# A change to a kernel

A Trainium2 kernel in raw Bass. Each change is traced through the code before it is run; then its result is given, and at the end why.

## The inputs

From the reference program:

~~~python
D_MODEL = 1024
BATCH = 1
SEQ = 1024
DEPTH = 1
HEAD_DIM = 64
Q_BLOCK = 128
CONV_WIDTH = 3
CONV_CH = 256
DSA_HEADS = 4
IDX_HEADS = 4
IDX_DIM = 64
DSA_TOPK_MAX = 256
FOX_HEADS = 4
SWA_HEADS = 4
SWA_KV_HEADS = 2
WINDOW = 128
N_BRANCH = 4
BRANCH_WIDTH = 256
D_FF = -(-8 * D_MODEL // (3 * 256)) * 256
RMS_EPS = 1e-6
N_MOD = 6
IN_SIZES = (
    CONV_CH, CONV_CH, CONV_CH,
    DSA_HEADS * HEAD_DIM, HEAD_DIM, HEAD_DIM,
    IDX_HEADS * IDX_DIM, IDX_DIM, IDX_HEADS,
    FOX_HEADS * HEAD_DIM, FOX_HEADS * HEAD_DIM, FOX_HEADS * HEAD_DIM, FOX_HEADS,
    SWA_HEADS * HEAD_DIM, SWA_KV_HEADS * HEAD_DIM, SWA_KV_HEADS * HEAD_DIM,
    N_BRANCH * D_MODEL,
)
IN_WIDTH = sum(IN_SIZES)
kernel_name = "hybrid_gated_parallel_mixers"
_drawn_inputs = setup_inputs
def setup_inputs(seed: int = 0) -> dict:
    key = jax.random.key(seed)
    ks = jax.random.split(key, 16)
    nrm = lambda k, shape, s: jax.random.normal(k, shape, jnp.float32) * s
    return {
        "x": nrm(ks[0], (BATCH, SEQ, D_MODEL), 1.0),
        "c": nrm(ks[1], (BATCH, D_MODEL), 1.0),
        "w_ada": nrm(ks[2], (DEPTH, D_MODEL, N_MOD * D_MODEL), 0.5 * D_MODEL ** -0.5),
        "b_ada": nrm(ks[3], (DEPTH, N_MOD * D_MODEL), 0.02),
        "norm_g": 1.0 + nrm(ks[4], (DEPTH, 4, D_MODEL), 0.05),
        "w_in": nrm(ks[5], (DEPTH, D_MODEL, IN_WIDTH), D_MODEL ** -0.5),
        "conv_w": nrm(ks[6], (DEPTH, CONV_WIDTH, CONV_CH), CONV_WIDTH ** -0.5),
        "fox_bias": 2.0 + nrm(ks[7], (DEPTH, FOX_HEADS), 0.5),
        "swa_sinks": nrm(ks[8], (DEPTH, SWA_HEADS), 0.5),
        "w_branch": nrm(ks[9], (DEPTH, N_BRANCH, BRANCH_WIDTH, D_MODEL), BRANCH_WIDTH ** -0.5),
        "w_o": nrm(ks[10], (DEPTH, D_MODEL, D_MODEL), D_MODEL ** -0.5),
        "w_gate": nrm(ks[11], (DEPTH, D_MODEL, D_FF), D_MODEL ** -0.5),
        "w_up": nrm(ks[12], (DEPTH, D_MODEL, D_FF), D_MODEL ** -0.5),
        "w_down": nrm(ks[13], (DEPTH, D_FF, D_MODEL), D_FF ** -0.5),
    }
def setup_inputs(seed=0):
    import zlib
    import numpy as np
    out = dict(_drawn_inputs(seed))
    spreads = {}
    factors = {'fox_bias': 2.905, 'swa_sinks': 8.0}
    for name, (base, spread) in spreads.items():
        noise = np.random.default_rng([zlib.crc32(name.encode()), seed]).standard_normal(out[name].shape)
        drawn = base * np.exp(spread * noise) if base else spread * noise
        out[name] = __import__('jax').numpy.asarray(drawn.astype(out[name].dtype))
    for name, factor in factors.items():
        out[name] = (out[name] * factor).astype(out[name].dtype)
    return out
~~~

## The kernel

This version passes the check below. Parts that the changes do not touch are left out, as marked.

~~~python
from contextlib import ExitStack, contextmanager
import concourse.bass as bass
from concourse import mybir
F32 = mybir.dt.float32
F32R = mybir.dt.float32r
BF16 = mybir.dt.bfloat16
ALU = mybir.AluOpType
ACT = mybir.ActivationFunctionType
P = 128
D = 1024
L = 1024
KT = D // P
TT = L // P
HALF = 512
HD = 64
HEADS = 4
BW = 256
BT = BW // P
FF = -(-8 * D // (3 * 256)) * 256
FT = FF // P
FG = FT // 2
TOPK = min(256, L // 4)
KB0 = TOPK // P
WINDOW = 128
EPS = 1e-6
SCORE_ROUNDS, SWA_ROUNDS = 4, (5, 7)
BIG = 1e30
TAKEN = -3e38
VD, VF, VS, VWI, VFF = 0, 64, 320, 448, 452
VN = 456
T_IDX, T_CONV, T_FOX, T_SWA, T_AFS = 0, 3, 9, 13, 16
T_DSA = T_AFS + 3 * KT
T_GD = T_DSA + 3
T_WO = T_GD + KT
T_WO2 = T_WO + KT
T_FFN = T_WO2 + KT
GT = (KT + BT) * P
FFN_AT = (0, 1, 3, 5)
FFN_AHEAD = ((1,), (2, 3), (4, 5), (6,))
U_FOX, U_SWA, U_DSA = 0, HEADS * TT, HEADS * TT + TT
O_FOX, O_SWA, O_DSA = 0, 2 * TT, 3 * TT
MIX0 = 1
class Order:
    def __init__(self, eng, sem):
        self.eng, self.sem, self.base, self.k = eng, sem, 0, 0
    def mark(self, ins):
        ins.then_inc(self.sem, 1)
        self.k += 1
    def wait(self):
        self.eng.wait_ge(self.sem, self.base + self.k)
    def then_wait(self, ins):
        self.mark(ins)
        self.wait()
    @contextmanager
    def loop(self, n, per):
        start = self.base + self.k
        with self.eng.Fori(0, n) as i:
            self.base, self.k = start + i * per, 0
            yield i
            assert self.k == per, (self.k, per)
        self.base, self.k = start + n * per, 0
def build(nc, x, w_z, w_v, w_gates, w_o, w_ffn, w_ada, cols, rows, per_head, consts, window_bias, distance, out):
    with ExitStack() as ctx:
        def sb(name, shape, dt=F32):
            return ctx.enter_context(nc.sbuf_tensor(name, shape, dt))
        def sem(name):
            return ctx.enter_context(nc.semaphore(name))
# ... lines 68 to 73 left out
        region_a = sb("region_a", [P, 8 * L])
# ... lines 75 to 98 left out
        ps = ctx.enter_context(nc.psum_tensor("ps", [P, 8, HALF], F32))
        ya_dram = nc.dram_tensor("ya_dram", (P, BT, L), F32, kind="Internal").ap()
        mix_dram = nc.dram_tensor("mix_dram", (P, KT, L), F32, kind="Internal").ap()
# ... lines 102 to 118 left out
        y_tok = [region_b[:, at:at + BW], diag[:, :, :].rearrange("p a n -> p (a n)")]
        raw_v = region_b[:, TT * VN:TT * VN + KT * VN]
        ada_raw = [region_b[:, i * D:(i + 1) * D] for i in range(3)]
        ada_sum2 = region_b[:, TT * VN:TT * VN + 4 * D].rearrange("p (c n) -> p c n", c=4)
        x1 = region_b[:, :].rearrange("p (t n) -> p t n", t=8)
        ada_sum1 = region_c[:, :].rearrange("p (c n) -> p c n", c=2)
        forget = ada_sum1
        y_s = region_c[:, :].rearrange("p (c n) -> p c n", c=BT)
        g_row = [region_c[:, 0:L], region_c[:, L:2 * L]]
# ... lines 128 to 131 left out
        def y_hi(buf):
            return y_t[:, buf, 0]
        def y_lo(buf):
            return y_t[:, buf, 1]
        vw = y_t[:, :, :, :, :].rearrange("p a b c n -> p (a b c n)")
        vw_hi_flat, vw_lo_flat = vw[:, 0:KT * VN], vw[:, 4 * L:4 * L + KT * VN]
        vw_hi, vw_lo = (v.rearrange("p (k n) -> p k n", k=KT) for v in (vw_hi_flat, vw_lo_flat))
        vw_half = [slice(i * KT // 2 * VN, (i + 1) * KT // 2 * VN) for i in range(2)]
        ys = [vw[:, i * L:(i + 1) * L] for i in range(8)]
        stacks = {T_IDX: ("q", (ys[0], ys[1]), region_c[:, 0:L]), T_IDX + 1: ("q", (ys[2], ys[3]), region_c[:, L:2 * L]),
# ... lines 142 to 150 left out
        rows_of = [slice(0, HD), slice(HD, P)]
        def lo_halves(T):
            return 2 * sum(t < T for t in stack_order)
        s_pack = sem("s_pack")
        s_rows = sem("s_rows")
        s_xt = [sem(f"s_xt{t}") for t in range(TT)]
        s_x = sem("s_x")
        s_ada = [sem(f"s_ada{i}") for i in range(3)]
        s_ada_used = sem("s_ada_used")
        s_raw = [sem("s_raw0"), sem("s_raw1")]
        s_rawv = sem("s_rawv")
        s_w_hi = sem("s_w_hi")
        s_w_lo = sem("s_w_lo")
        s_vw_hi = sem("s_vw_hi")
        s_vw_lo = sem("s_vw_lo")
        s_silu = sem("s_silu")
        s_mod = sem("s_mod")
        s_root = sem("s_root")
        s_norm = sem("s_norm")
        s_ht = sem("s_ht")
        s_hval = sem("s_hval")
        s_hval_act = sem("s_hval_act")
# ... lines 173 to 214 left out
        s_ot = sem("s_ot")
# ... lines 216 to 222 left out
        s_yf = sem("s_yf")
# ... lines 224 to 234 left out
        def group_of(u):
            kind, b, h = units[u]
            if kind == "fox":
                return O_FOX + h // 2 * TT + b, h % 2 == 0, h % 2 == 1
            if kind == "swa":
                return O_SWA + b, True, True
            return O_DSA + b, h == 0, h == HEADS - 1
        def group_bank(u):
            return ps[:, 2 + group_of(u)[0] % 2, :]
        def group_turned(u, y):
            kind, b, h = units[u]
            src = group_bank(u)[:, BW:2 * BW].rearrange("p (c n) -> p c n", c=BT)
            q = slice(b * P, (b + 1) * P)
            if kind == "fox":
                return y[:, h // 2, q], src[:, 0]
            return y[:, :, q], src
        def window_cols(ap, b):
            v = ap.rearrange("p (h n) -> p h n", h=HEADS)
            return v[:, :, P:2 * P] if b == 0 else v
        def logits_ps(u):
            return ps[:, 4 + 2 * (u % 2):6 + 2 * (u % 2), :].rearrange("p a n -> p (a n)")
        def z_dest(T, half):
            c = slice(half * HALF, (half + 1) * HALF)
            if T < T_FOX:
                return z[:, (0, 1, 2, 3, 0, 2)[T - T_CONV], c], 1.0
            if T < T_AFS:
                return z[:, T - T_SWA, c], HD ** -0.5 if T < T_SWA + 2 else 1.0
            assert False, T
        def wo_place(T):
            dt, half = (T - T_WO) % KT, int(T >= T_WO2)
            return dt, half, 6 * half + dt % 2
        def stack_scale(T):
            return HD ** -0.5 if stacks[T][0] == "q" and T >= T_FOX else 1.0
        def stack_parts(T):
            kind, hi, _ = stacks[T]
            return [(slice(0, P), hi[0])] if kind == "k" else list(zip(rows_of, hi))
        def score_units(n):
            every = [(b, h) for b in range(KB0, TT) for h in range(HEADS)]
            return [(i, *every[i]) for i in range(3 * n, min(3 * n + 3, len(every)))]
        def gate_tiles(T):
            return T_AFS <= T < T_DSA or T_GD <= T < T_WO
        def width(T):
            return GT if gate_tiles(T) else D
# ... lines 278 to 281 left out
        def _(sp):
            sp.dma_start(col_pack[:, :], cols).then_inc(s_pack, 16)
            sp.dma_start(head_pack[:, :], per_head).then_inc(s_pack, 16)
            sp.dma_start(const[:, :, :], consts).then_inc(s_pack, 16)
            def ada_load(n, chunk, k):
                if n >= 3:
                    sp.wait_ge(s_ada_used, n - 2)
                sp.dma_start(ada_raw[n % 3], w_ada[chunk, k]).then_inc(s_ada[n % 3], 16)
            def tile_load(T, src, i=0, step=0):
                if T >= 2:
                    sp.wait_ge(s_w_lo, T - 1 + i * step)
                sp.dma_start(raw[:, T % 2, 0:src.shape[-1]], src).then_inc(s_raw[T % 2], 16)
            def x_load(t):
                sp.dma_start(xs[:, t], x[t * P:(t + 1) * P, :]).then_inc(s_xt[t], 16)
            x_load(0)
            x_load(1)
            for chunk in range(2):
                for k in range(KT):
                    ada_load(chunk * KT + k, chunk, k)
                sp.dma_start(raw_v[:, vw_half[chunk]], w_v[:, vw_half[chunk]]).then_inc(s_rawv, 16)
            for t in range(2, TT):
                x_load(t)
            for T in range(T_AFS):
                tile_load(T, w_z[T])
                if T == T_FOX:
                    for ch in range(BT):
# ... lines 308 to 311 left out
            for j in range(2):
                tile_load(T_AFS + j, w_gates[j])
            sp.wait_ge(s_of, O_SWA)
            sp.wait_ge(s_ya_out, 16 * BT)
            for ch in range(BT):
                sp.dma_start(ya_back[:, ch], ya_dram[:, ch, :]).then_inc(s_ya_in, 16)
            with sp.Fori(0, 3 * KT // 2 - 1) as i:
                for j in range(2):
                    tile_load(T_AFS + 2 + j, w_gates[i * 2 + (2 + j)], i, 2)
            tile_load(T_DSA, w_z[T_AFS])
            tile_load(T_DSA + 1, w_z[T_AFS + 1])
            for dt in range(KT):
                sp.wait_ge(s_mix, MIX0 + 2 * (2 * KT + dt + 1))
                sp.dma_start(mix_dram[:, dt, :], z[:, dt]).then_inc(s_spill, 16)
            sp.dma_start(region_d[:, :], distance).then_inc(s_table, 16)
            tile_load(T_DSA + 2, w_z[T_AFS + 2])
            for j in range(2):
                tile_load(T_GD + j, w_gates[3 * KT + j])
            sp.wait_ge(s_of, O_DSA + TT)
            sp.wait_ge(s_spill, 16 * KT)
            for dt in range(KT):
                sp.dma_start(z[:, dt], mix_dram[:, dt, :]).then_inc(s_refill, 16)
            for k in range(KT):
                for j in range(4):
                    ada_load(2 * KT + 4 * k + j, 2 + j, k)
                T = T_GD + 2 + k
                tile_load(T, w_gates[3 * KT + T - T_GD] if T < T_WO else w_o[T - T_WO])
            sp.wait_ge(s_ada_used, 6 * KT)
            for j in range(2):
                sp.dma_start(ada_raw[1 + j], rows[j:j + 1, :].partition_broadcast(P)).then_inc(s_rows, 16)
                sp.dma_start(g_row[j], rows[2 + j:3 + j, :].partition_broadcast(P)).then_inc(s_rows, 16)
            for dt in range(2, 4):
                tile_load(T_WO + dt, w_o[dt])
            sp.wait_ge(s_mod, 4)
            for t in range(TT):
                sp.dma_start(x1[:, t], x[t * P:(t + 1) * P, :]).then_inc(s_x, 16)
            for T in range(T_WO + 4, T_FFN):
                tile_load(T, w_o[(T - T_WO) % KT])
            with sp.Fori(0, FG) as i:
                for j in range(6):
                    tile_load(T_FFN + j, w_ffn[i * 6 + j], i, 6)
            for t in range(TT):
                sp.wait_ge(s_final, t + 1)
                sp.dma_start(out[t * P:(t + 1) * P, :], x1[:, t]).then_inc(s_out, 16)
            sp.wait_ge(s_out, 16 * TT)
        @block.tensor
        def _(pe):
            def product(o, a_hi, a_lo, m_hi, m_lo, first, last):
                pe.matmul(o, a_hi, m_hi, start=first, stop=False)
                pe.matmul(o, a_hi, m_lo, start=False, stop=False)
                return pe.matmul(o, a_lo, m_hi, start=False, stop=last)
            def tile_half(o, slot, half, k0=0, n=KT, m_hi=h_hi, m_lo=h_lo, ready=None):
                for k in range(n):
                    if ready is not None:
                        pe.wait_ge(ready, k + 1)
                    w = slice((k0 + k) * P, (k0 + k + 1) * P)
                    c = slice(half * HALF, (half + 1) * HALF)
                    mm = product(o, w_t[:, slot, 0, w], w_t[:, slot, 1, w], m_hi[:, k, c], m_lo[:, k, c],
                                 k == 0, k == n - 1)
                return mm
            def turn_x(t):
                pe.wait_ge(s_norm, t + 1)
                if t >= 2:
                    pe.wait_ge(s_hval, 2 * (t - 1))
                for k in range(KT):
                    mm = pe.transpose(ps[:, 2 * (t % 2) + k // 4, (k % 4) * P:(k % 4 + 1) * P],
                                      xs[:, t, k * P:(k + 1) * P], ident)
                mm.then_inc(s_ht, 1)
            def norm_x1(t):
                pe.wait_ge(s_norm, TT + t + 1)
                pe.wait_ge(s_hval, 2 * TT + max(t - 1, 0))
                if t >= 2:
                    pe.wait_ge(s_hval_act, t - 1)
                for k in range(KT):
                    mm = pe.matmul(ps[:, 2 * (t % 2) + k // 4, (k % 4) * P:(k % 4 + 1) * P],
                                   x1[:, t, k * P:(k + 1) * P], diag[:, t % 2, :], start=True, stop=True)
                mm.then_inc(s_ht, 1)
            pe.wait_ge(s_pack, 48)
            for t in range(2):
                turn_x(t)
            for c in range(2):
                pe.wait_ge(s_ada_used, (c + 1) * KT)
                for k in range(KT):
                    mm = pe.matmul(ps[:, 5, c * KT + k:c * KT + k + 1], ada_sum1[:, c, k * P:(k + 1) * P],
                                   ones[:, 0:1], start=True, stop=True)
            mm.then_inc(s_mod, 1)
            def token_major(t):
                pe.wait_ge(s_h, 2 * (t + 1))
                if t >= 2:
                    pe.wait_ge(s_vn, t - 1)
                c = slice(t * P, (t + 1) * P)
                for k in range(KT):
                    if t == 0 and k == KT // 2:
                        pe.wait_ge(s_vw_lo, 2)
                    mm = product(ps[:, 4 + t % 2, 0:VN], h_hi[:, k, c], h_lo[:, k, c], vw_hi[:, k, :],
                                 vw_lo[:, k, :], k == 0, k == KT - 1)
                mm.then_inc(s_v, 1)
            pe.wait_ge(s_vw_lo, 1)
            pe.wait_ge(s_mod, 2)
            for t in range(2, TT):
                turn_x(t)
                token_major(t - 2)
            token_major(TT - 2)
            token_major(TT - 1)
            def z_half(T, half):
                e = 2 * T + half
                if half == 0:
                    pe.wait_ge(s_w_lo, T + 1)
                if e >= 2:
                    pe.wait_ge(s_zf, e - 1)
                if T - 1 in stacks:
                    pe.wait_ge(s_z_lo, lo_halves(T - 1) + half + 1)
                tile_half(ps[:, half, :], T % 2, half).then_inc(s_z, 1)
            def z_group(T0, n):
                for T in range(T0, T0 + n):
                    z_half(T, 0)
                    z_half(T, 1)
            def wo_tile(T):
                _, half, bank = wo_place(T)
                pe.wait_ge(s_w_lo, T + 1)
                pe.wait_ge(s_zf, 2 * (T - (T > T_WO)))
                tile_half(ps[:, bank, :], T % 2, half, ready=s_mix_lo if T == T_WO else None).then_inc(s_z, 2)
            def stack_product(o, Tq, Tk, head, q, k):
                i = head % 2
                _, keys, keys_lo = stacks[Tk]
                queries, hi_rows = stacks[Tq][1][i], rows_of[i]
                pe.matmul(o, queries[:, q], keys[i % len(keys)][:, k], start=True, stop=False)
                return pe.matmul(o, queries[hi_rows, q], keys_lo[hi_rows, k], start=False, stop=True)
# ... lines 440 to 457 left out
            def forget_sums(h0):
                for j in range(2):
                    pe.wait_ge(s_fu, h0 + j + 1)
                    if h0 == 0:
                        pe.wait_ge(s_relu, r)
                    for c in range(2):
                        mm = pe.matmul(ps[:, 4 + 2 * j + c, :], minus, lg[j][:, c * HALF:(c + 1) * HALF],
                                       start=True, stop=True)
                    mm.then_inc(s_fp, 1)
# ... lines 467 to 492 left out
            def turn(u):
                kind, b, h = units[u]
                pe.wait_ge(s_exp, u + 1)
                if u >= 1:
                    pe.wait_ge(s_pt, u)
                blocks = [2 * hh + c for hh in range(HEADS) for c in ((0, 1) if b else (1,))] \
                    if kind == "swa" else range(b + 1)
                for c in blocks:
                    mm = pe.transpose(ps[:, c // 4, (c % 4) * P:(c % 4 + 1) * P],
                                      lg[u % 2][:, c * P:(c + 1) * P], ident)
                mm.then_inc(s_t, 1)
# ... lines 504 to 522 left out
            def turn_out(u):
                g, _, last = group_of(u)
                if not last:
                    return
                pe.wait_ge(s_y_tok, g + 1)
                for c in range(1 if units[u][0] == "fox" else BT):
                    mm = pe.transpose(group_bank(u)[:, BW + c * P:BW + (c + 1) * P],
                                      y_tok[g % 2][:, c * P:(c + 1) * P], ident)
                mm.then_inc(s_turned, 1)
# ... lines 532 to 565 left out
            def gate_pairs(T0, buf):
                with pe.Fori(0, KT // 2) as i:
                    for j in range(2):
                        pe.wait_ge(s_w_lo, i * 2 + (T0 + j + 1))
                        for half in range(2):
                            pe.wait_ge(s_zf, i * 4 + (2 * (T0 + j) + half - 1))
                            slot = (T0 + j) % 2
                            tile_half(ps[:, half, :], slot, half)
                            tile_half(ps[:, 2 + half, :], slot, half, KT, BT, y_hi(buf), y_lo(buf)) \
                                .then_inc(s_z, 1)
# ... lines 576 to 589 left out
            for j, chunk in ((0, 0), (1, 3)):
                for c in range(2):
                    mm = pe.matmul(ps[:, 4 + 2 * j + c, :], ones, ada_sum2[:, chunk, c * HALF:(c + 1) * HALF],
                                   start=True, stop=True)
            pe.wait_ge(s_zf, 2 * T_WO)
            for c in range(2):
                for k in range(KT):
                    mm = pe.matmul(ps[:, 3, c * KT + k:c * KT + k + 1], ada_sum2[:, 1 + c, k * P:(k + 1) * P],
                                   ones[:, 0:1], start=True, stop=True)
            mm.then_inc(s_mod, 1)
            for T in range(T_WO, T_WO2):
                wo_tile(T)
            pe.wait_ge(s_mod, 4)
            def turn_o(t):
                if t >= 1:
                    pe.wait_ge(s_x1, t)
                for k in range(KT):
                    mm = pe.transpose(ps[:, 4 + k // 4, (k % 4) * P:(k % 4 + 1) * P],
                                      z[:, k, t * P:(t + 1) * P], ident)
                mm.then_inc(s_ot, 1)
            for dt in range(KT):
                wo_tile(T_WO2 + dt)
                if dt == 0:
                    pe.wait_ge(s_zf, 2 * T_WO2)
                if dt % 2 == 0:
                    turn_o(dt // 2)
                elif dt >= 3:
                    norm_x1((dt - 3) // 2)
            pe.wait_ge(s_zf, 2 * T_FFN)
            turn_o(TT // 2)
            for t in range(TT // 2 - 1, TT):
# ... lines 621 to 624 left out
            with pe.Fori(0, FG) as i:
                for j in range(4):
                    f, up = j // 2, j % 2
                    pe.wait_ge(s_w_lo, i * 6 + (T_FFN + FFN_AT[j] + 1))
                    for half in range(2):
                        if j == 0 and half == 1:
# ... lines 631 to 635 left out
                for q in range(2 * TT):
# ... lines 637 to 639 left out
                    if q == TT:
                        pe.wait_ge(s_a_lo, i * 4 + 4)
                    pe.wait_ge(s_yf, i * 16 + (q + 1))
                    for f in range(2):
                        tok = slice(t * P, (t + 1) * P)
# ... lines 645 to 649 left out
        def _(act):
            order = Order(act, act_order)
            def split_hi(T, i=0, step=0, n=None):
                act.wait_ge(s_raw[T % 2], 16 * (T // 2 + 1) + i * (8 * step))
                if T >= 2:
                    act.wait_ge(s_z, 2 * (T - 1) + i * (2 * step))
                n = n or width(T)
                act.activation(w_t[:, T % 2, 0, 0:n], raw[:, T % 2, 0:n], ACT.Copy).then_inc(s_w_hi, 1)
# ... lines 658 to 677 left out
            def z_group(T0, n):
                for T in range(T0, T0 + n):
                    z_half(T, 0)
                    z_half(T, 1)
            def h_hi_part(v):
                t, kh = (v // 2) % TT, v % 2
                if v < 2 * TT:
                    act.wait_ge(s_hval, v + 1)
                else:
                    act.wait_ge(s_hval_act if kh else s_hval, t + 1 + (0 if kh else 2 * TT))
                act.activation(h_hi[:, 4 * kh:4 * kh + 4, t * P:(t + 1) * P],
                               h_tmp[:, kh * HALF:(kh + 1) * HALF].rearrange("p (k n) -> p k n", k=4),
                               ACT.Copy).then_inc(s_h_hi, 1)
            def square_sum(src, col, squares):
                order.then_wait(act.activation(squares, src, ACT.Square, accum_out=stat[:, col:col + 1]))
            def banks(b):
                return ps[:, b:b + 2, :].rearrange("p a n -> p (a n)")
            def roots(c0, c1, s):
                act.activation(root[:, c0:c1], stat[:, c0:c1], ACT.Sqrt, scale=1.0 / D,
                               bias=eps[:, 0:1]).then_inc(s, 1)
            act.wait_ge(s_pack, 48)
            act.activation(silu_c[:, :], c_col, ACT.Silu).then_inc(s_silu, 1)
            act.wait_ge(s_mix, MIX0)
            def vw_hi_half(i):
                act.wait_ge(s_rawv, 16 * (i + 1))
                act.activation(vw_hi_flat[:, vw_half[i]], raw_v[:, vw_half[i]], ACT.Copy).then_inc(s_vw_hi, 1)
            def x_root(t):
                act.wait_ge(s_xt[t], 16)
                square_sum(xs[:, t], t, banks(6))
                roots(t, t + 1, s_root)
            def v_out(t):
                act.wait_ge(s_v, t + 1)
                act.activation(vn[:, t, :], ps[:, 4 + t % 2, 0:VN], ACT.Copy).then_inc(s_vn, 1)
# ... lines 711 to 739 left out
            def group_hi(u):
                g, _, last = group_of(u)
                if not last or units[u][0] == "swa":
                    return
                act.wait_ge(s_turned, g + 1)
                dst, src = group_turned(u, y_hi(1))
                act.activation(dst, src, ACT.Copy).then_inc(s_o_hi, 1)
# ... lines 747 to 790 left out
            def gate_pairs(T0, m0):
                with act.Fori(0, KT // 2) as i:
                    for j in range(2):
                        T = T0 + j
                        split_hi(T + 1, i, 2, GT)
                        for half in range(2):
                            act.wait_ge(s_z, i * 4 + (2 * T + half + 1))
                            act.wait_ge(s_mix, i * 4 + (MIX0 + m0 + 2 * j + half))
                            act.activation(sig, ps[:, half, :], ACT.Sigmoid)
                            act.activation(prj, ps[:, 2 + half, :], ACT.Copy).then_inc(s_zf, 1)
# ... lines 801 to 810 left out
            def wo_tile(T):
                split_hi(T + 1)
                dt, half, bank = wo_place(T)
                act.wait_ge(s_z, 2 * T + 2)
                act.activation(z[:, dt, half * HALF:(half + 1) * HALF], ps[:, bank, :], ACT.Copy).then_inc(s_zf, 2)
            def o_root(t):
                act.wait_ge(s_ot, t + 1)
                square_sum(banks(4), TT + t, ys[0])
                roots(TT + t, TT + t + 1, s_oroot)
            def x1_root(t):
                act.wait_ge(s_x1, t + 1)
                square_sum(x1[:, t], 2 * TT + t, ys[0])
                roots(2 * TT + t, 2 * TT + t + 1, s_root)
            def h_values(t):
                act.wait_ge(s_ht, TT + t + 1)
                act.wait_ge(s_h, 2 * (TT + t))
                for kk in range(KT // 2, KT):
                    ins = act.activation(h_tmp[:, kk * P:(kk + 1) * P],
                                         ps[:, 2 * (t % 2) + 1, (kk - KT // 2) * P:(kk - KT // 2 + 1) * P],
                                         ACT.Identity, scale=mod_col[:, 3, kk:kk + 1], bias=mod_col[:, 2, kk:kk + 1])
                ins.then_inc(s_hval_act, 1)
            def second_h(t):
                h_values(t)
                h_hi_part(2 * (TT + t))
                h_hi_part(2 * (TT + t) + 1)
# ... lines 836 to 852 left out
            def ffn_group(i, last):
                def split(m):
                    T = T_FFN + m
                    act.wait_ge(s_raw[T % 2], 16 * (T // 2 + 1) + i * 48)
                    if m in (2, 4):
                        dst = y_hi(1)[:, m // 2 - 1, :]
                    else:
                        j = {0: 0, 1: 1, 3: 2, 5: 3, 6: 4}[m]
                        act.wait_ge(s_z, i * 8 + (2 * (T_FFN + j) - 2))
                        dst = w_t[:, (T_FFN + j) % 2, 0, 0:D]
                    act.activation(dst, raw[:, T % 2, 0:D], ACT.Copy).then_inc(s_w_hi, 1)
                for j in range(4):
                    for m in FFN_AHEAD[j]:
                        if m < 6 or not last:
                            split(m)
                    f, up = j // 2, j % 2
                    for half in range(2):
                        n = 2 * f + half
                        c = slice(half * HALF, (half + 1) * HALF)
                        if up:
                            act.wait_ge(s_a, i * 4 + (n + 1))
                            act.activation(y_hi(0)[:, f, c], act2[half], ACT.Copy).then_inc(s_a_hi, 1)
                        else:
                            act.wait_ge(s_z, i * 8 + (2 * (T_FFN + j) + half + 1))
                            if n == 0:
                                act.wait_ge(s_h, 4 * TT)
                            if f:
                                act.wait_ge(s_a_lo, i * 4 + (half + 1))
                            act.activation(act2[half], ps[:, half, :], ACT.Silu).then_inc(s_silu2, 1)
# ... lines 882 to 884 left out
            for t in range(TT):
                act.wait_ge(s_yf, 4 + 16 * (FG - 1) + 2 * (t + 1))
                square_sum(z[:, t], t, banks(0))
                roots(t, t + 1, s_yroot)
        @block.gpsimd
        def _(pool):
            order = Order(pool, pool_order)
            pool.memset(eps[:, :], EPS).then_inc(s_mix, 1)
            def split_lo(T, i=0, step=0, n=None):
                n = n or width(T)
                pool.wait_ge(s_w_hi, T + 1 + i * step)
                pool.tensor_tensor(w_t[:, T % 2, 1, 0:n], raw[:, T % 2, 0:n],
                                   w_t[:, T % 2, 0, 0:n].bitcast(F32), ALU.subtract).then_inc(s_w_lo, 1)
            def h_lo_part(v):
                pool.wait_ge(s_h_hi, v + 1)
                t, kh = (v // 2) % TT, v % 2
                at = (slice(None), slice(4 * kh, 4 * kh + 4), slice(t * P, (t + 1) * P))
                pool.tensor_tensor(h_lo[at], h_tmp[:, kh * HALF:(kh + 1) * HALF].rearrange("p (k n) -> p k n", k=4),
                                   h_hi[at].bitcast(F32), ALU.subtract).then_inc(s_h, 1)
            for i, part in enumerate(vw_half):
                pool.wait_ge(s_vw_hi, i + 1)
                pool.tensor_tensor(vw_lo_flat[:, part], raw_v[:, part], vw_hi_flat[:, part].bitcast(F32),
                                   ALU.subtract).then_inc(s_vw_lo, 1)
            for t in range(TT):
                h_lo_part(2 * t)
                h_lo_part(2 * t + 1)
                if t == 2:
                    split_lo(0)
            def stack_moves(T):
                kind, hi, lo = stacks[T]
                if kind == "q":
                    pool.wait_ge(s_z_lo, lo_halves(T) + 2)
                else:
                    pool.wait_ge(s_zf, 2 * T + 2)
                for i in range(2):
                    src = (lo if kind == "q" else hi[i])[rows_of[i]]
                    pool.dma_start(hi[i][rows_of[1 - i]], src).then_inc(s_moved[T], 16)
# ... lines 922 to 925 left out
            def gate_pairs(T0, first):
                with order.loop(KT // 2, 0 if first else 4) as i:
                    for j in range(2):
                        T = T0 + j
# ... lines 930 to 939 left out
            pool.wait_ge(s_ya_hi, 1)
            pool.tensor_tensor(y_lo(0), ya_back[:, :, :], y_hi(0).bitcast(F32), ALU.subtract).then_inc(s_ya, 1)
            gate_pairs(T_AFS, True)
            pool.wait_ge(s_ys_hi, 1)
            pool.tensor_tensor(y_lo(0), y_s, y_hi(0).bitcast(F32), ALU.subtract).then_inc(s_ys, 1)
            pool.wait_ge(s_mix, MIX0 + 2 * KT)
            gate_pairs(T_AFS + KT, False)
# ... lines 947 to 953 left out
            gate_pairs(T_GD, False)
            for T in range(T_WO, T_FFN):
                split_lo(T + 1)
                dt = T - T_WO2
                if dt >= 3 and dt % 2:
                    for v in range(dt - 3, dt - 1):
                        h_lo_part(2 * TT + v)
            for v in range(2 * TT + KT - 2, 4 * TT):
                h_lo_part(v)
            pool.wait_ge(s_ot, TT)
            for q in range(4):
                pool.memset(region_a[:, q * 2 * L:(q + 1) * 2 * L], 0.0).then_inc(s_yf, 1)
            def ffn_group(i, last):
                def split(m):
                    T = T_FFN + m
                    pool.wait_ge(s_w_hi, i * 6 + (T + 1))
                    if m in (2, 4):
                        hi, lo = y_hi(1)[:, m // 2 - 1, :], y_lo(1)[:, m // 2 - 1, :]
                    else:
                        slot = (T_FFN + {0: 0, 1: 1, 3: 2, 5: 3, 6: 4}[m]) % 2
                        hi, lo = w_t[:, slot, 0, 0:D], w_t[:, slot, 1, 0:D]
                    pool.tensor_tensor(lo, raw[:, T % 2, 0:D], hi.bitcast(F32), ALU.subtract).then_inc(s_w_lo, 1)
                for j in range(4):
                    for m in FFN_AHEAD[j]:
                        if m < 6 or not last:
                            split(m)
                    for half in range(2) if j in (1, 3) else ():
                        f = j // 2
                        c = slice(half * HALF, (half + 1) * HALF)
                        pool.wait_ge(s_a_hi, i * 4 + (2 * f + half + 1))
                        pool.tensor_tensor(y_lo(0)[:, f, c], act2[half], y_hi(0)[:, f, c].bitcast(F32),
                                           ALU.subtract).then_inc(s_a_lo, 1)
            with pool.Fori(0, FG - 1) as i:
                ffn_group(i, False)
            ffn_group(FG - 1, True)
            for t in range(TT):
                pool.wait_ge(s_y_norm, t + 1)
                pool.tensor_tensor(x1[:, t], x1[:, t], z[:, t], ALU.add).then_inc(s_final, 1)
        @block.vector
        def _(dve):
# ... lines 994 to 996 left out
            order.mark(dve.tensor_copy(tri_b[:, :], tri))
            def ada(n, k, dst):
                dve.wait_ge(s_ada[n % 3], 16 * (n // 3 + 1))
                src, s = ada_raw[n % 3], silu_c[:, k:k + 1]
                if k == 0:
                    ins = dve.tensor_scalar(dst, src, s, None, ALU.mult)
                else:
                    dve.wait_ge(s_ada_used, n - (0 if n < 2 * KT else 3))
                    ins = dve.scalar_tensor_tensor(dst, src, s, dst, ALU.mult, ALU.add)
                ins.then_inc(s_ada_used, 1)
            def normed_x(t):
                dve.wait_ge(s_root, t + 1)
                order.then_wait(dve.reciprocal(rstd[:, t:t + 1], root[:, t:t + 1]))
                dve.tensor_scalar(xs[:, t], xs[:, t], rstd[:, t:t + 1], None, ALU.mult).then_inc(s_norm, 1)
            dve.wait_ge(s_silu, 1)
            for k in range(KT):
                ada(k, k, ada_sum1[:, 0])
            normed_x(0)
            normed_x(1)
            for k in range(KT):
                ada(KT + k, k, ada_sum1[:, 1])
            def mod_columns(at, i, g):
                dve.tensor_tensor(mod_col[:, i, :], at[:, 0:KT], bias_col[i], ALU.add)
                order.then_wait(dve.tensor_tensor(mod_col[:, i + 1, :], at[:, KT:2 * KT], bias_col[i + 1], ALU.add))
                return dve.scalar_tensor_tensor(mod_col[:, i + 1, :], mod_col[:, i + 1, :], 1.0, g, ALU.add, ALU.mult)
            dve.wait_ge(s_mod, 1)
            mod_columns(ps[:, 5, :], 0, g0_col).then_inc(s_mod, 1)
            dve.wait_ge(s_mod, 2)
            def make_diag(t, col):
                if t >= 2:
                    dve.wait_ge(s_ht, TT + t - 1)
                dve.tensor_scalar(diag[:, t % 2, :], ident, rstd[:, col:col + 1], None, ALU.mult) \
                   .then_inc(s_norm, 1)
            def h_values(count, i):
                dve.wait_ge(s_ht, count + 1)
                for kh in range(2 if count < TT else 1):
                    v = 2 * count + kh
                    if v >= 2:
                        dve.wait_ge(s_h, v - 1)
                    for k in range(4):
                        kk = 4 * kh + k
                        ins = dve.tensor_scalar(h_tmp[:, kk * P:(kk + 1) * P],
                                                ps[:, 2 * (count % 2) + kh, k * P:(k + 1) * P],
                                                mod_col[:, i + 1, kk:kk + 1], mod_col[:, i, kk:kk + 1],
                                                ALU.mult, ALU.add)
                    ins.then_inc(s_hval, 1)
            for t in range(TT):
                h_values(t, 0)
                if t + 2 < TT:
                    normed_x(t + 2)
            dve.wait_ge(s_vn, TT)
            f3, fa, fe = (lf[:, i, :].rearrange("p (t h) -> p t h", t=TT) for i in (0, 1, 2))
            order.then_wait(dve.tensor_tensor(f3, vn[:, :, VFF:VFF + HEADS],
                                              fox_b.unsqueeze(1).broadcast_to((P, TT, HEADS)), ALU.add))
            dve.scalar_tensor_tensor(lf[:, 1, :], lf[:, 0, :], -1.0, lf[:, 0, :], ALU.mult, ALU.max) \
               .then_inc(s_fabs, 1)
            dve.wait_ge(s_fln, 1)
            order.then_wait(dve.scalar_tensor_tensor(lf[:, 2, :], lf[:, 0, :], 0.0, lf[:, 1, :], ALU.min,
                                                     ALU.subtract))
            def stack_lo_half(T, half):
                lo = stacks[T][2]
                c = slice(half * HALF, (half + 1) * HALF)
                dve.wait_ge(s_zf, 2 * T + half + 1)
                if T == T_FOX + 1 and half == 0:
                    dve.wait_ge(s_moved[T_FOX], 32)
                for rows_, hi in stack_parts(T):
                    ins = dve.scalar_tensor_tensor(lo[rows_, c], ps[rows_, half, :], stack_scale(T),
                                                   hi[rows_, c].bitcast(F32), ALU.mult, ALU.subtract)
                ins.then_inc(s_z_lo, 1)
            def stack_lo(T):
                for half in range(2):
                    stack_lo_half(T, half)
            for T in range(T_IDX, T_CONV):
                stack_lo(T)
            def top_k(blocks, n):
                order.wait()
                for b in blocks:
                    rounds_done[b] += n
                with dve.Fori(0, n):
                    for i, b in enumerate(blocks):
                        dve.max(top8[:, i, :], sc_at[b])
                    dve.drain()
                    for i, b in enumerate(blocks):
                        dve.match_replace(sc_at[b], top8[:, i, :], sc_at[b], TAKEN)
                    dve.drain()
# ... lines 1082 to 1113 left out
            def forget_spread(h0):
                for j in range(2):
                    spread = lg[j].rearrange("p (t n) -> p t n", t=TT)
                    dve.tensor_tensor(spread, upper.unsqueeze(1).broadcast_to((P, TT, P)),
                                      fe[:, :, h0 + j:h0 + j + 1].broadcast_to((P, TT, P)), ALU.mult) \
                       .then_inc(s_fu, 1)
# ... lines 1120 to 1133 left out
            def dsa_bias(u):
                _, b, h = units[u]
                n = (b + 1) * P
                slope = 2.0 ** -(HEADS + 1 + h)
                dist = region_d[:, L - n:L]
                if b < KB0:
                    order.mark(dve.tensor_scalar(spare[:, 0:n], dist, slope, None, ALU.mult))
                else:
                    order.mark(dve.scalar_tensor_tensor(spare[:, 0:n], dist, slope, sc_at[b], ALU.mult, ALU.add))
# ... lines 1143 to 1158 left out
            def group_lo(u):
# ... lines 1160 to 1167 left out
                else:
                    dve.wait_ge(s_o_hi, (g if kind == "fox" else g - TT) + 1)
                    dst, src = group_turned(u, y_lo(1))
                    hi, _ = group_turned(u, y_hi(1))
                    dve.tensor_tensor(dst, src, hi.bitcast(F32), ALU.subtract).then_inc(s_of, 1)
            def biased(u):
                kind, b, h = units[u]
# ... lines 1175 to 1241 left out
            for k in range(KT):
                for j in range(4):
                    ada(2 * KT + 4 * k + j, k, ada_sum2[:, j])
            for dt in range(KT):
                dve.wait_ge(s_mix_hi, dt + 1)
                dve.tensor_tensor(h_lo[:, dt], z[:, dt], h_hi[:, dt].bitcast(F32), ALU.subtract).then_inc(s_mix_lo, 1)
            dve.wait_ge(s_rows, 64)
            dve.wait_ge(s_mod, 3)
            for j in range(2):
                sums = ps[:, 4 + 2 * j:6 + 2 * j, :].rearrange("p a n -> p (a n)")
                order.then_wait(dve.tensor_tensor(ada_raw[1 + j], sums, ada_raw[1 + j], ALU.add))
                order.mark(dve.tensor_tensor(g_row[j], ada_raw[1 + j], g_row[j], ALU.mult))
            mod_columns(ps[:, 3, :], 2, g2_col).then_inc(s_mod, 1)
            dve.wait_ge(s_mod, 4)
            dve.wait_ge(s_x, 16 * TT)
            o = ps[:, 4:6, :].rearrange("p a n -> p (a n)")
            for t in range(TT + 1):
                if t < TT:
                    dve.wait_ge(s_oroot, t + 1)
                    c = TT + t
                    order.then_wait(dve.reciprocal(rstd[:, c:c + 1], root[:, c:c + 1]))
                    order.then_wait(dve.scalar_tensor_tensor(o, o, rstd[:, c:c + 1], g_row[0], ALU.mult, ALU.mult))
                    dve.tensor_tensor(x1[:, t], o, x1[:, t], ALU.add).then_inc(s_x1, 1)
                if t >= 1:
                    h_values(TT + t - 1, 2)
                if t < TT:
                    dve.wait_ge(s_root, TT + t + 1)
                    c = 2 * TT + t
                    order.then_wait(dve.reciprocal(rstd[:, c:c + 1], root[:, c:c + 1]))
                    make_diag(t, c)
            dve.wait_ge(s_yf, 4)
            def y_norm(t):
                dve.wait_ge(s_yroot, t + 1)
                order.then_wait(dve.reciprocal(rstd[:, t:t + 1], root[:, t:t + 1]))
                dve.scalar_tensor_tensor(z[:, t], z[:, t], rstd[:, t:t + 1], g_row[1], ALU.mult, ALU.mult) \
                   .then_inc(s_y_norm, 1)
            def ffn_group(i, last):
                for f in range(2):
                    for half in range(2):
                        n = 2 * f + half
                        dve.wait_ge(s_silu2, i * 4 + (n + 1))
                        dve.wait_ge(s_z, i * 8 + (2 * (T_FFN + 2 * f + 1) + half + 1))
                        dve.tensor_tensor(act2[half], ps[:, 2 + half, :], act2[half], ALU.mult).then_inc(s_a, 1)
                for q in range(2 * TT):
                    t, c = q // 2, q % 2
                    dst = z[:, t, c * HALF:(c + 1) * HALF]
                    dve.wait_ge(s_y, i * 16 + (q + 1))
                    dve.tensor_tensor(dst, ps[:, 4 + q % 4, :], dst, ALU.add).then_inc(s_yf, 1)
                    if last and c and t >= 1:
                        y_norm(t - 1)
# ... lines 1292 to 1295 left out
def _host():
    import numpy as np
    i, j = np.arange(P)[:, None], np.arange(P)[None, :]
    f = np.float32
    consts = np.stack([(i == j).astype(f), np.where(j <= i, 0, -BIG).astype(f), (i <= j).astype(f),
                       np.ones((P, P), f), -np.ones((P, P), f)], 1)
    j = np.arange(2 * P)[None, :]
    dist = i - j + P
    window = np.stack([np.where((dist >= 0) & (dist < WINDOW), -(2.0 ** -(h + 1)) * dist, -BIG)
                       for h in range(HEADS)], 1).astype(f).reshape(P, HEADS * 2 * P)
    distance = -(i + (L - P) - np.arange(L)[None, :]).astype(f)
    return consts, window, distance
def kernel(x, c, w_ada, b_ada, norm_g, w_in, conv_w, fox_bias, swa_sinks, w_branch, w_o, w_gate, w_up, w_down):
# ... lines 1309 to 1311 left out
    x, c, w_ada, b_ada, norm_g, w_in, conv_w, fox_bias, swa_sinks, w_branch, w_o, w_gate, w_up, w_down = (
        np.asarray(a) for a in (x, c, w_ada, b_ada, norm_g, w_in, conv_w, fox_bias, swa_sinks, w_branch, w_o,
                                w_gate, w_up, w_down))
    w_in, w_ada, b_ada, norm_g = w_in[0], w_ada[0], b_ada[0], norm_g[0]
    w_branch, w_o, w_gate, w_up, w_down = w_branch[0], w_o[0], w_gate[0], w_up[0], w_down[0]
# ... lines 1317 to 1319 left out
    def span(a, n=P):
        return list(range(a, a + n))
    def tile(w, columns):
        return w[:, columns].reshape(-1, P, len(columns)).transpose(1, 0, 2).reshape(P, -1)
# ... lines 1324 to 1331 left out
    w_v = tile(w_in, span(d_v, 64) + span(f_v, 256) + span(s_v, 128) + span(d_wi, 4) + span(f_f, 4))
# ... lines 1333 to 1346 left out
    def column(v):
        return v.reshape(KT, P).T
# ... lines 1349 to 1360 left out
    for name, a in feeds.items():
        a = np.ascontiguousarray(a)
        arrays[f"in_{name}"] = a
        args[name] = nc.dram_tensor(f"in_{name}", a.shape, mybir.dt.from_np(a.dtype), kind="ExternalInput").ap()
    args["out"] = nc.dram_tensor("out", (L, D), F32, kind="ExternalOutput").ap()
# ... lines 1366 to 1369 left out
~~~

## The check

Each version is built for the chip and then run in the instruction-level simulator with its race detector on. The run must end, and the outputs must be finite and agree with the reference within bounds. A version can fail by a data race, a semaphore race, a deadlock, NaN or inf, wrong values, a read of memory that it has not written, or a refusal by the build. The simulator fills memory that was never written with NaN and refuses most reads of bytes that still belong to an earlier tile. The race detector takes semaphore waits and drains, with what follows from them, as order. Queue order serves between TensorE's matmuls and transposes, except in the row-tile case below; on another engine it does not order a compute instruction's write after an earlier compute instruction's read, whatever the distance. It also counts as data races, when nothing orders them, two engines on one PSUM bank and 32-partition quadrant, reads included; two matmuls from different row tiles of one tiling mode into one bank and quadrant; and two Pool instructions in which different Q7 cores both read or both write the same 16 partitions, the cores being counted from each operand's start partition. A wait on an engine's compute instruction covers its earlier compute instructions. Most reads of SBUF or PSUM bytes last written under another tensor's name are refused, padding included.

## Change 1, to the kernel above

~~~diff
--- before.py
+++ after.py
@@ -154,7 +154,6 @@
         s_pack = sem("s_pack")
         s_rows = sem("s_rows")
         s_xt = [sem(f"s_xt{t}") for t in range(TT)]
-        s_x = sem("s_x")
         s_ada = [sem(f"s_ada{i}") for i in range(3)]
         s_ada_used = sem("s_ada_used")
         s_raw = [sem("s_raw0"), sem("s_raw1")]
@@ -163,6 +162,7 @@
         s_w_lo = sem("s_w_lo")
         s_vw_hi = sem("s_vw_hi")
         s_vw_lo = sem("s_vw_lo")
+        s_vw_lo2 = sem("s_vw_lo2")
         s_silu = sem("s_silu")
         s_mod = sem("s_mod")
         s_root = sem("s_root")
@@ -293,12 +293,13 @@
                 sp.dma_start(raw[:, T % 2, 0:src.shape[-1]], src).then_inc(s_raw[T % 2], 16)
             def x_load(t):
                 sp.dma_start(xs[:, t], x[t * P:(t + 1) * P, :]).then_inc(s_xt[t], 16)
-            x_load(0)
-            x_load(1)
             for chunk in range(2):
                 for k in range(KT):
                     ada_load(chunk * KT + k, chunk, k)
-                sp.dma_start(raw_v[:, vw_half[chunk]], w_v[:, vw_half[chunk]]).then_inc(s_rawv, 16)
+            x_load(0)
+            x_load(1)
+            for part in vw_half:
+                sp.dma_start(raw_v[:, part], w_v[:, part]).then_inc(s_rawv, 16)
             for t in range(2, TT):
                 x_load(t)
             for T in range(T_AFS):
@@ -340,13 +341,12 @@
             for j in range(2):
                 sp.dma_start(ada_raw[1 + j], rows[j:j + 1, :].partition_broadcast(P)).then_inc(s_rows, 16)
                 sp.dma_start(g_row[j], rows[2 + j:3 + j, :].partition_broadcast(P)).then_inc(s_rows, 16)
-            for dt in range(2, 4):
-                tile_load(T_WO + dt, w_o[dt])
-            sp.wait_ge(s_mod, 4)
-            for t in range(TT):
-                sp.dma_start(x1[:, t], x[t * P:(t + 1) * P, :]).then_inc(s_x, 16)
-            for T in range(T_WO + 4, T_FFN):
+            for T in range(T_WO + 2, T_FFN):
                 tile_load(T, w_o[(T - T_WO) % KT])
+                if T == T_WO + 4:
+                    sp.wait_ge(s_mod, 4)
+                for t in range(2 * (T - T_WO - 4), 2 * (T - T_WO - 3)) if T_WO + 4 <= T < T_WO2 else ():
+                    sp.dma_start(x1[:, t], x[t * P:(t + 1) * P, :]).then_inc(s_xt[t], 16)
             with sp.Fori(0, FG) as i:
                 for j in range(6):
                     tile_load(T_FFN + j, w_ffn[i * 6 + j], i, 6)
@@ -387,8 +387,6 @@
                                    x1[:, t, k * P:(k + 1) * P], diag[:, t % 2, :], start=True, stop=True)
                 mm.then_inc(s_ht, 1)
             pe.wait_ge(s_pack, 48)
-            for t in range(2):
-                turn_x(t)
             for c in range(2):
                 pe.wait_ge(s_ada_used, (c + 1) * KT)
                 for k in range(KT):
@@ -402,10 +400,12 @@
                 c = slice(t * P, (t + 1) * P)
                 for k in range(KT):
                     if t == 0 and k == KT // 2:
-                        pe.wait_ge(s_vw_lo, 2)
+                        pe.wait_ge(s_vw_lo2, 1)
                     mm = product(ps[:, 4 + t % 2, 0:VN], h_hi[:, k, c], h_lo[:, k, c], vw_hi[:, k, :],
                                  vw_lo[:, k, :], k == 0, k == KT - 1)
                 mm.then_inc(s_v, 1)
+            for t in range(2):
+                turn_x(t)
             pe.wait_ge(s_vw_lo, 1)
             pe.wait_ge(s_mod, 2)
             for t in range(2, TT):
@@ -901,10 +901,10 @@
                 at = (slice(None), slice(4 * kh, 4 * kh + 4), slice(t * P, (t + 1) * P))
                 pool.tensor_tensor(h_lo[at], h_tmp[:, kh * HALF:(kh + 1) * HALF].rearrange("p (k n) -> p k n", k=4),
                                    h_hi[at].bitcast(F32), ALU.subtract).then_inc(s_h, 1)
-            for i, part in enumerate(vw_half):
-                pool.wait_ge(s_vw_hi, i + 1)
-                pool.tensor_tensor(vw_lo_flat[:, part], raw_v[:, part], vw_hi_flat[:, part].bitcast(F32),
-                                   ALU.subtract).then_inc(s_vw_lo, 1)
+            part = vw_half[0]
+            pool.wait_ge(s_vw_hi, 1)
+            pool.tensor_tensor(vw_lo_flat[:, part], raw_v[:, part], vw_hi_flat[:, part].bitcast(F32),
+                               ALU.subtract).then_inc(s_vw_lo, 1)
             for t in range(TT):
                 h_lo_part(2 * t)
                 h_lo_part(2 * t + 1)
@@ -960,9 +960,6 @@
                         h_lo_part(2 * TT + v)
             for v in range(2 * TT + KT - 2, 4 * TT):
                 h_lo_part(v)
-            pool.wait_ge(s_ot, TT)
-            for q in range(4):
-                pool.memset(region_a[:, q * 2 * L:(q + 1) * 2 * L], 0.0).then_inc(s_yf, 1)
             def ffn_group(i, last):
                 def split(m):
                     T = T_FFN + m
@@ -1009,12 +1006,10 @@
                 order.then_wait(dve.reciprocal(rstd[:, t:t + 1], root[:, t:t + 1]))
                 dve.tensor_scalar(xs[:, t], xs[:, t], rstd[:, t:t + 1], None, ALU.mult).then_inc(s_norm, 1)
             dve.wait_ge(s_silu, 1)
-            for k in range(KT):
-                ada(k, k, ada_sum1[:, 0])
+            for chunk in range(2):
+                for k in range(KT):
+                    ada(chunk * KT + k, k, ada_sum1[:, chunk])
             normed_x(0)
-            normed_x(1)
-            for k in range(KT):
-                ada(KT + k, k, ada_sum1[:, 1])
             def mod_columns(at, i, g):
                 dve.tensor_tensor(mod_col[:, i, :], at[:, 0:KT], bias_col[i], ALU.add)
                 order.then_wait(dve.tensor_tensor(mod_col[:, i + 1, :], at[:, KT:2 * KT], bias_col[i + 1], ALU.add))
@@ -1040,8 +1035,14 @@
                                                 mod_col[:, i + 1, kk:kk + 1], mod_col[:, i, kk:kk + 1],
                                                 ALU.mult, ALU.add)
                     ins.then_inc(s_hval, 1)
+            normed_x(1)
             for t in range(TT):
                 h_values(t, 0)
+                if t == 0:
+                    part = vw_half[1]
+                    dve.wait_ge(s_vw_hi, 2)
+                    dve.tensor_tensor(vw_lo_flat[:, part], raw_v[:, part], vw_hi_flat[:, part].bitcast(F32),
+                                      ALU.subtract).then_inc(s_vw_lo2, 1)
                 if t + 2 < TT:
                     normed_x(t + 2)
             dve.wait_ge(s_vn, TT)
@@ -1253,11 +1254,11 @@
                 order.mark(dve.tensor_tensor(g_row[j], ada_raw[1 + j], g_row[j], ALU.mult))
             mod_columns(ps[:, 3, :], 2, g2_col).then_inc(s_mod, 1)
             dve.wait_ge(s_mod, 4)
-            dve.wait_ge(s_x, 16 * TT)
             o = ps[:, 4:6, :].rearrange("p a n -> p (a n)")
             for t in range(TT + 1):
                 if t < TT:
                     dve.wait_ge(s_oroot, t + 1)
+                    dve.wait_ge(s_xt[t], 32)
                     c = TT + t
                     order.then_wait(dve.reciprocal(rstd[:, c:c + 1], root[:, c:c + 1]))
                     order.then_wait(dve.scalar_tensor_tensor(o, o, rstd[:, c:c + 1], g_row[0], ALU.mult, ALU.mult))
@@ -1269,6 +1270,9 @@
                     c = 2 * TT + t
                     order.then_wait(dve.reciprocal(rstd[:, c:c + 1], root[:, c:c + 1]))
                     make_diag(t, c)
+            dve.wait_ge(s_ot, TT)
+            for q in range(4):
+                dve.memset(region_a[:, q * 2 * L:(q + 1) * 2 * L], 0.0).then_inc(s_yf, 1)
             dve.wait_ge(s_yf, 4)
             def y_norm(t):
                 dve.wait_ge(s_yroot, t + 1)
~~~

### Trace

1. The hunks in order.
- Semaphore `s_x` is removed; `s_vw_lo2` is added.
- SP start: `x_load(0)` and `x_load(1)` move behind all 16 `ada_load`s; the two `raw_v` DMAs on `s_rawv` are now adjacent.
- SP late: the `x1[:, t]` loads are spread among the `w_o` tile loads and count on `s_xt[t]`; the `s_mod >= 4` wait follows `tile_load(T_WO + 4)`.
- PE: `turn_x(0)` and `turn_x(1)` (banks 0 to 3) move behind the bank 5 matmuls; `token_major(0)` waits on `s_vw_lo2 >= 1`.
- Pool: only `vw_half[0]` of `vw_lo_flat` is written; the `s_ot` wait and the `region_a` memsets leave.
- DVE: both ada chunks come first, then `normed_x(0)`; `normed_x(1)` follows `mod_columns`; the second `vw_lo` half is written after `h_values(0, 0)`.
- DVE late: `s_xt[t] >= 32` replaces `s_x >= 128`; the `s_ot` wait and four memsets on `s_yf` arrive.

2. `s_rawv`. The increments are `sp.dma_start(raw_v[:, part], w_v[:, part]).then_inc(s_rawv, 16)`, twice. The waits are in `vw_hi_half(i)`: `act.wait_ge(s_rawv, 16 * (i + 1))`, so 16 for half 0 and 32 for half 1. The calls of `vw_hi_half` are left out. The function has no other wait, and Pool's `s_vw_hi >= 1` followed by a read of half 0 needs a call with `i = 0`.

3. What separated the two DMAs before? SP issued half 0 after `ada_load(7)`, then `ada_load(8)` to `ada_load(15)`, then half 1. Each of those loads has `sp.wait_ge(s_ada_used, n - 2)`, up to 13. DVE reaches ada `n = 8` only after `normed_x(0)` and `normed_x(1)`, which wait for `s_root >= 2` from ACT. So the old half 1 DMA stood behind ACT's `x_root(1)`, and behind any ACT instruction placed before it, such as a `vw_hi_half(0)` wait. Whether the call stood there is in the unprinted lines.

4. What separates them now? Both DMAs are issued by `for part in vw_half:` with no wait between them. SP's last wait before them is `s_ada_used >= 13`. In the new DVE order those 13 increments depend only on `s_silu` and `s_ada`, and SiLU precedes the definition of `vw_hi_half` in ACT's stream. So the second DMA is not behind ACT's wait for 16, wherever that call stands.

5. Can 16 be met by a mixture? Each DMA covers 128 partitions of 4 × 456 = 1824 floats. The Trainium skill, "DMA: Bandwidth & Descriptors", states that such a transfer runs on 16 engines, each posting +1 after its own data. It states that HWDGE completion is not FIFO per issuing engine. It warns that with two DMAs in flight on one semaphore, the later one's early completions can fill the earlier one's count. Eight engines finishing both halves give 16 while the other eight have not landed half 0. The wait for 16 can therefore be met by half 0's increment, by half 1's, or by a mix. ACT's copy of `raw_v[:, vw_half[0]]` follows that wait. The wait for 32 is sound. This is a semaphore race, and the wait precedes the read that it fails to protect.

6. Does the new start deadlock before that point? SP's ada loads need `s_ada_used`, which DVE gives after `s_silu >= 1` and `s_ada`. SiLU needs only `s_pack >= 48`. All 16 ada steps run without x. SP then issues x0, x1 and both `raw_v` halves. ACT's first waits, on `s_xt[0]` or `s_rawv`, are released by those. The wait for 16 is reached.

7. PE and DVE around `s_mod`. PE waits for `s_ada_used` 8 and 16, writes bank 5, and sets `s_mod` to 1. DVE runs `normed_x(0)` (`s_norm` 1), `mod_columns` (`s_mod` 2), then `normed_x(1)` (`s_norm` 2). `turn_x(0)` writes banks 0 and 1 while DVE reads bank 5, so no bank is shared. `pe.wait_ge(s_mod, 2)` still precedes `token_major(1)`'s write to bank 5. `h_values(0, 0)` waits for `s_ht >= 1` from `turn_x(0)`, which needs only `s_norm >= 1`.

8. The second `vw_lo` half on DVE. It waits for `s_vw_hi >= 2`, which covers both ACT copies and, through ACT's wait for 32, both DMAs. The operands are all SBUF from partition 0, and DVE already uses this subtract form in `group_lo`. It writes columns 1824 to 3647 and Pool writes 0 to 1823. PE reads `vw_lo[:, 4]` onward after `s_vw_lo2 >= 1`. `raw_v` is `region_b[3648:7296]`, clear of `ada_raw` at 0 to 3071. A cycle would need ACT's `vw_hi_half(1)` to stand behind something that needs `normed_x(2)` or `h_values(1)`; that order is in the left-out lines.

9. Late `x1` loads. `T_WO2 = T_WO + 8`. At offset 4 the range is t = 0, 1; at 5 it is 2, 3; at 6 it is 4, 5; at 7 it is 6, 7. All eight are loaded. `tile_load(T_WO + 4)` needs `s_w_lo >= T_WO + 3`, that is tile `T_WO + 2` split, which needs `s_z >= 2 * (T_WO + 1)` from `wo_tile(T_WO)`. PE runs that tile without `s_mod >= 4`, so there is no cycle. `s_mod` reaches 4 on DVE's last `mod_columns` instruction, which covers its earlier reads of `ada_raw`; PE's reads of `ada_sum2` are covered through `s_mod >= 3`.

10. `s_xt[t]` reuse. The first DMA brings 16 and ACT waits for it in `x_root(t)`. The second DMA is issued after `s_mod >= 4`, which follows DVE's `normed_x(t)` and so ACT's wait. DVE's `s_xt[t] >= 32` then names one DMA alone.

11. Memsets on DVE. `dve.wait_ge(s_ot, TT)` follows the last `turn_o`, which reads `z` after `s_zf >= 2 * T_FFN`, the same guard Pool had. `turn_o(7)` needs `s_x1 >= 7`, given inside the loop above, so the wait is met. The four memsets write disjoint quarters, and `dve.wait_ge(s_yf, 4)` orders the later accumulation into `z`. Pool loses the `s_ot` wait: its `split(2)` writes `y_lo(1)` after `s_w_hi`, and ACT's squares scratch `ys[0]` lies in `y_hi(0)`, which is apart from it.

12. Weighing. The late changes close on `s_mod >= 4`, `s_xt[t] >= 32` and `s_ot >= TT`. The one open fault is the wait `s_rawv >= 16` with two unordered DMAs on that semaphore. It is present on every schedule and lies at the kernel's start. The unprotected read of `raw_v` comes after the wait, so the semaphore race should be reported first. A data race report on `raw_v` is the second possibility.

Verdict before the run: it fails with a semaphore race (chance of passing: 10 in 100).

### Result

The version failed with a semaphore race.

~~~text
SemaphoreRace: Activation (I-4792) waits for semaphore $116 s_rawv >= 16, which can be met by SP (I-88) (incremented it to 16) and also by SP (I-89) (incremented it to 32): on hardware the wait may pass after either.
~~~

## Trying a fix

Step 5 found this: Activation's `s_rawv >= 16` in `vw_hi_half(0)` can be met by SP I-88, likely half 0, or I-89, likely half 1. A repair must make each half's wait countable by its own DMA alone; separate semaphores do so and keep the loads adjacent.

~~~diff
--- before.py
+++ after.py
@@ -158,5 +158,5 @@
         s_ada_used = sem("s_ada_used")
         s_raw = [sem("s_raw0"), sem("s_raw1")]
-        s_rawv = sem("s_rawv")
+        s_rawv = [sem("s_rawv0"), sem("s_rawv1")]
         s_w_hi = sem("s_w_hi")
         s_w_lo = sem("s_w_lo")
@@ -299,6 +299,6 @@
             x_load(0)
             x_load(1)
-            for part in vw_half:
-                sp.dma_start(raw_v[:, part], w_v[:, part]).then_inc(s_rawv, 16)
+            for i, part in enumerate(vw_half):
+                sp.dma_start(raw_v[:, part], w_v[:, part]).then_inc(s_rawv[i], 16)
             for t in range(2, TT):
                 x_load(t)
@@ -700,5 +700,5 @@
             act.wait_ge(s_mix, MIX0)
             def vw_hi_half(i):
-                act.wait_ge(s_rawv, 16 * (i + 1))
+                act.wait_ge(s_rawv[i], 16)
                 act.activation(vw_hi_flat[:, vw_half[i]], raw_v[:, vw_half[i]], ACT.Copy).then_inc(s_vw_hi, 1)
             def x_root(t):
~~~

Each semaphore receives one increment of 16 and has one wait for 16, so no other DMA can meet it. DVE's `s_vw_hi >= 2` still covers both halves, since ACT waits for each before its copy. One semaphore is added. A left-out use of `s_rawv` would break the build, which is unlikely. The remaining risk is a second fault in the moved memsets, `x1` loads or `vw_lo` half that the first one hid. Chance of passing: 86 in 100.

The patched version passed the check.

The run confirms that one semaphore per `raw_v` half cures the fault; nothing was run on a chip. No overlap and no part of the change is given up. "A repair must make each half's wait countable by its own DMA alone" is too strong: an SP wait on `s_vw_hi >= 1` before the second load would also order it behind ACT's wait. That I-88 loads half 0 and I-89 half 1 follows from the printed loop and the counts in the message. That no left-out line uses `s_rawv` as a single semaphore was a guess, which the passing build bears out.

## Why change 1 failed

A wait for at least a count is safe from an increment that it did not count if that increment is ordered after the wait, or after the increments that it counted. The second `raw_v` DMA was neither. The Trainium skill, "DMA: Bandwidth & Descriptors", asks for one semaphore per in-flight buffer.

Before the change, SP's `ada_load` waits led through DVE's `normed_x(1)` to ACT's roots; the calls of `vw_hi_half` are left out, and with them whether ACT's wait stood before those roots.

A chip could be harmed: ACT could copy half 0 before it has landed. That page reports stale reads from this pattern on trn2.

The trace in hindsight. Steps 4 and 5 decided it, by the right cause. Step 4 is inexact in "those 13 increments depend only on `s_silu` and `s_ada`": DVE also waits on `s_ada_used` for `k > 0`, its own chain; the conclusion stands. Step 6 passed over ACT's `s_mix >= MIX0`, which precedes the calls of `vw_hi_half` and is met by Pool's first memset. Steps 2, 3 and 8 rested on the left-out calls of `vw_hi_half`, and step 11's placing of `z` in `region_a` was assumed. The message confirms that a wait for 16 exists. The patched version keeps the DVE subtract, the late `x1` loads and the DVE memsets, and its pass settles step 8's cycle doubt and the safety claimed in steps 9 to 11 for the simulator. No separate data race on `raw_v`, the second possibility of step 12, showed up in it.

To carry over. When a change moves DMA issues or reorders a consumer's stream, check every semaphore shared by two DMAs with a wait below the full sum: the later DMA must still be ordered behind that wait or behind the increments that it counts, or each DMA needs its own semaphore.
